# A change to a kernel

A Trainium2 kernel in raw Bass for eight cores. Each change is traced through the code before it is run; then its result is given, and at the end why.

## The inputs

From the reference program:

~~~python
D_MODEL = 1024
BATCH = 1
SEQ = 1024
DEPTH = 1
HY_WIDTH = 768
HY_ORDER = 2
HY_SHORT_CONV = 3
HY_EMB_DIM = 33
HY_FILTER_HIDDEN = 64
HY_FAST_DECAY = 0.3
HY_SLOW_DECAY = 1.5
HY_DECAY_TARGET = 1e-2
HY_MOD_SHIFT = 0.0
HEAD_DIM = 64
HEADS_PER_GROUP = 8
DILATED_GROUPS = ((128, 1), (512, 4), (2048, 16))
N_GROUPS = 3
AT_HEADS = N_GROUPS * HEADS_PER_GROUP
AT_QKV = AT_HEADS * HEAD_DIM
AT_WIDTH = HEADS_PER_GROUP * HEAD_DIM
BAND_BLOCK = 64
NORM_EPS = 1e-6
NEG_INF = -1e30
IN_COLS = 3 * HY_WIDTH + HY_WIDTH + 3 * AT_QKV + AT_WIDTH + 2 * D_MODEL
kernel_name = 'hybrid_hyena_dilated_attn_encoder_block'
_drawn_inputs = setup_inputs
def setup_inputs(seed: int = 0) -> dict:
    key = jax.random.key(seed)
    ks = jax.random.split(key, 20)
    f32 = jnp.float32
    def nrm(k, shape, scale):
        return jax.random.normal(k, shape, f32) * scale
    return {
        'x': nrm(ks[0], (BATCH, SEQ, D_MODEL), 1.0),
        'norm_g': 1.0 + nrm(ks[1], (DEPTH, D_MODEL), 0.05),
        'w_in': nrm(ks[2], (DEPTH, D_MODEL, IN_COLS), D_MODEL ** -0.5),
        'b_in': nrm(ks[3], (DEPTH, IN_COLS), 0.02),
        'conv_w': nrm(ks[4], (DEPTH, HY_SHORT_CONV, 3 * HY_WIDTH), HY_SHORT_CONV ** -0.5),
        'conv_b': nrm(ks[5], (DEPTH, 3 * HY_WIDTH), 0.02),
        'hf_w1': nrm(ks[6], (DEPTH, HY_EMB_DIM, HY_FILTER_HIDDEN), HY_EMB_DIM ** -0.5),
        'hf_b1': nrm(ks[7], (DEPTH, HY_FILTER_HIDDEN), 0.02),
        'hf_w2': nrm(ks[8], (DEPTH, HY_FILTER_HIDDEN, HY_FILTER_HIDDEN), HY_FILTER_HIDDEN ** -0.5),
        'hf_b2': nrm(ks[9], (DEPTH, HY_FILTER_HIDDEN), 0.02),
        'hf_w3': nrm(ks[10], (DEPTH, HY_FILTER_HIDDEN, HY_FILTER_HIDDEN), HY_FILTER_HIDDEN ** -0.5),
        'hf_b3': nrm(ks[11], (DEPTH, HY_FILTER_HIDDEN), 0.02),
        'hf_w4': nrm(ks[12], (DEPTH, HY_FILTER_HIDDEN, HY_ORDER * 2 * HY_WIDTH), 0.02),
        'hf_freq': 1.0 + nrm(ks[13], (DEPTH, HY_FILTER_HIDDEN), 0.05),
        'hy_skip': nrm(ks[14], (DEPTH, HY_ORDER, HY_WIDTH), 0.1),
        'q_norm_g': 1.0 + nrm(ks[15], (DEPTH, HEAD_DIM), 0.05),
        'k_norm_g': 1.0 + nrm(ks[16], (DEPTH, HEAD_DIM), 0.05),
        'w_hy_out': nrm(ks[17], (DEPTH, HY_WIDTH, D_MODEL), HY_WIDTH ** -0.5),
        'w_at_out': nrm(ks[18], (DEPTH, AT_WIDTH, D_MODEL), AT_WIDTH ** -0.5),
        'w_out': nrm(ks[19], (DEPTH, D_MODEL, D_MODEL), D_MODEL ** -0.5),
    }
def setup_inputs(seed=0):
    import zlib
    import numpy as np
    out = dict(_drawn_inputs(seed))
    spreads = {}
    factors = {'hf_b1': 4.566,
     'hf_b2': 4.061,
     'hf_b3': 3.887,
     'q_norm_g': 8.0,
     'k_norm_g': 8.0,
     'hf_freq': 2.681}
    for name, (base, spread) in spreads.items():
        noise = np.random.default_rng([zlib.crc32(name.encode()), seed]).standard_normal(out[name].shape)
        drawn = base * np.exp(spread * noise) if base else spread * noise
        out[name] = jnp.asarray(drawn.astype(out[name].dtype))
    for name, factor in factors.items():
        out[name] = (out[name] * factor).astype(out[name].dtype)
    return out
~~~

## The kernel

This version passes the check below. Parts that the changes do not touch are left out, as marked.

~~~python
from contextlib import ExitStack
import concourse.bass as bass
from concourse import mybir
F32 = mybir.dt.float32
F32R = mybir.dt.float32r
ACT = mybir.ActivationFunctionType
ALU = mybir.AluOpType
CORES = 8
P = 128
D = 1024
S = 1024
KT = D // P
# ... lines 13 to 40 left out
        self.nc, self.at, self.end = nc, start, end
# ... lines 42 to 49 left out
def sems(ctx, nc, *names):
    return [ctx.enter_context(nc.semaphore(n)) for n in names]
class Panels:
    ELEMS = 2048
    def __init__(self, ctx, nc, name, arena, sources, raw, more=None):
# ... lines 55 to 61 left out
        self.loaded = sems(ctx, nc, *[f"{name}_loaded{b}" for b in range(self.n_raw)])
        self.high_done, self.low_done = sems(ctx, nc, f"{name}_high", f"{name}_low")
# ... lines 64 to 69 left out
    def load(self, eng, u):
        b = u % self.n_raw
        if u >= self.n_raw:
            eng.wait_ge(self.low_done, u - self.n_raw + 1)
        src = self.sources[u]
        eng.dma_start(self.raw[b][:].rearrange("p (k n) -> p k n", k=src.shape[1]), src).then_inc(self.loaded[b], 16)
# ... lines 76 to 80 left out
    def low(self, dve, u):
        dve.wait_ge(self.high_done, u + 1)
        dve.tensor_tensor(self.slot(u)[:, 1, :], self.raw[u % self.n_raw][:], self.slot(u)[:, 0, :].bitcast(F32),
                          ALU.subtract).then_inc(self.low_done, 1)
# ... lines 85 to 90 left out
def normalise(nc, ps, keep, arena, io):
# ... lines 92 to 100 left out
    with ExitStack() as ctx:
        x_in = sems(ctx, nc, *[f"x_in{t}" for t in range(RING)])
        gain_in, table_in, rows_clear, rows_ready, cols_full, cols_kept = sems(
            ctx, nc, "gain_in", "table_in", "rows_clear", "rows_ready", "cols_full", "cols_kept")
        squared, mean_done, root_done, rstd_done, scaled, turned, x_high, x_low = sems(
            ctx, nc, "squared", "mean_done", "root_done", "rstd_done", "x_scaled", "x_turned", "x_high", "x_low")
        bank = lambda t: ps[:, 2 * (t % 3):2 * (t % 3) + 2, :].rearrange("p a (k n) -> p (a k) n", n=P)
        with nc.Block() as block:
# ... lines 109 to 159 left out
            def _(dve):
                def mean(t):
                    dve.wait_ge(squared, t + 1)
                    dve.tensor_scalar(stat[:, 1, t:t + 1], stat[:, 0, t:t + 1], 1.0 / D, EPS, ALU.mult, ALU.add).then_inc(mean_done, 1)
# ... lines 164 to 170 left out
                def low(t):
                    _, dst, col = tiles[t]
                    dve.wait_ge(x_high, t + 1)
                    dve.tensor_tensor(dst[1][:, :, col:col + P], bank(t), dst[0][:, :, col:col + P].bitcast(F32),
                                      ALU.subtract).then_inc(x_low, 1)
# ... lines 176 to 212 left out
def hyena_in(nc, ps, keep, arena, io, v_tok, x1_tok):
# ... lines 214 to 226 left out
    with ExitStack() as ctx:
        tok_out = sems(ctx, nc, "tok_out0", "tok_out1")
        proj_done, bank_free, z_clear, z_ready, conv_step, conv_done, turned, tok_ready, gate_ready, mul_done = sems(
            ctx, nc, "proj_done", "bank_free", "z_clear", "z_ready", "conv_step", "conv_done", "turned", "tok_ready",
            "gate_ready", "mul_done")
        mask_in, mlp_clear, mlp_in, mlp_prod, mlp_step, mlp_done = sems(
            ctx, nc, "mask_in", "mlp_clear", "mlp_in", "mlp_prod", "mlp_step", "mlp_done")
        with nc.Block() as block:
# ... lines 235 to 343 left out
            def _(dve):
                def taps(n, out, sources, count):
                    tap = [cols_p[:, n + 18 * j:n + 18 * j + 1] for j in range(3)]
                    shift = cols_p[:, ROW_CONV_B + n:ROW_CONV_B + n + 1]
                    dve.tensor_scalar(out, sources[0], tap[0], shift, ALU.mult, ALU.add).then_inc(conv_step, 1)
                    dve.wait_ge(conv_step, count + 1)
                    dve.scalar_tensor_tensor(out, sources[1], tap[1], out, ALU.mult, ALU.add).then_inc(conv_step, 1)
                    dve.wait_ge(conv_step, count + 2)
                    dve.scalar_tensor_tensor(out, sources[2], tap[2], out, ALU.mult, ALU.add).then_inc(conv_done, 1)
# ... lines 353 to 366 left out
                def mlp_layer(n):
# ... lines 368 to 375 left out
                    next_step(dve.tensor_scalar(arg_x[:], src, cols_p[:, ROW_HF + n:ROW_HF + n + 1], cols_p[:, ROW_HF + 3:ROW_HF + 4],
                                                ALU.add, ALU.mult))
                    next_step(dve.tensor_scalar(turns[:], arg_x[:], INV_2PI, ROUND, ALU.mult, ALU.add))
                    next_step(dve.tensor_scalar(turns[:], turns[:], -ROUND, None, ALU.add))
                    for part in TWO_PI:
                        next_step(dve.scalar_tensor_tensor(arg_x[:], turns[:], -part, arg_x[:], ALU.mult, ALU.add))
# ... lines 382 to 411 left out
def own_inputs(nc, ps, keep, arena, later, io):
# ... lines 413 to 443 left out
    with ExitStack() as ctx:
        [bias_in] = sems(ctx, nc, "row_bias_in")
        eps_ready, qk_full, qk_kept, sq_ready, sum_full, root_ready, recip, normed, row_full, row_kept, gate_done = sems(
            ctx, nc, "eps_ready", "qk_full", "qk_kept", "qk_sq_ready", "qk_sum_full", "qk_root_ready", "qk_recip", "qk_normed",
            "row_full", "row_kept", "gate_done")
        [half_used] = sems(ctx, nc, "half_used")
# ... lines 450 to 459 left out
        with nc.Block() as block:
# ... lines 461 to 555 left out
            def _(dve):
# ... lines 557 to 572 left out
                for job, (kind, n) in enumerate(ROW_JOBS):
# ... lines 574 to 577 left out
                    for i in range(first_row[job], first_row[job + 1]):
                        dst = val[:, i, :] if kind == "v" else gate_of(n)
                        dve.wait_ge(row_full, i + 1)
                        dve.tensor_tensor(dst, ps[:, i % 8, :], bias[:], ALU.add).then_inc(row_kept, 1)
def attention(nc, ps, keep, arena, io, fetch_next):
# ... lines 583 to 592 left out
    with ExitStack() as ctx:
        table_in = sems(ctx, nc, "alibi_in0", "alibi_in1")
        sc_full, sc_ready, neg_ready, exp_done, pt_full, pt_kept, pv_done, rden_ready, o_ready, ot_full, ot_high, ot_low = sems(
            ctx, nc, "sc_full", "sc_ready", "neg_ready", "exp_done", "pt_full", "pt_kept", "pv_done", "rden_ready", "o_ready",
            "ot_full", "ot_high", "ot_low")
        with nc.Block() as block:
# ... lines 599 to 661 left out
            def _(dve):
                def mask_scores(e):
# ... lines 664 to 667 left out
                    dve.tensor_tensor_reduce(sc[:, e % 2, :], ps[:, 2 * (e % 2):2 * (e % 2) + 2, :].rearrange("p a n -> p (a n)"),
                                             table[:, e % 2, :], 0.125, -3e38, ALU.add, ALU.max, stat[:, 0, e:e + 1]).then_inc(sc_ready, 1)
# ... lines 670 to 688 left out
                dve.tensor_tensor(o_low[:].rearrange("p a n -> p (a n)"), ps[:, 0, :], o_high[:].rearrange("p a n -> p (a n)").bitcast(F32),
                                  ALU.subtract).then_inc(ot_low, 1)
# ... lines 691 to 693 left out
class MixInputs:
    def __init__(self, ctx, nc, low, io, v_tok, x1_tok):
# ... lines 696 to 699 left out
        self.folded = low.take("filter_folded", [P, 4, 2, 2, CH])
        self.dec = low.take("decay_chunk", [P, 4, 4, CH])
        self.tapped = low.take("filter_taps", [P, 2, 2, 2, 2, CH])
# ... lines 703 to 712 left out
        self.dft_in, self.w4_in, self.dec_in, self.v_in, self.x1_in = sems(ctx, nc, "dft_in", "w4_in", "dec_in", "v_in", "x1_in")
    def load_dec(self, eng, c):
        eng.dma_start(self.dec[:].rearrange("p a b c -> p (a b c)"), self.io["decay"][c]).then_inc(self.dec_in, 16)
    def load_v(self, eng, c):
        eng.dma_start(self.v[:].rearrange("p j c -> p (j c)"), self.v_tok[c].rearrange("(a b) n -> b a n", b=8)).then_inc(self.v_in, 16)
    def load_x1(self, eng, c):
        eng.dma_start(self.x1[:].rearrange("p j c -> p (j c)"), self.x1_tok[c].rearrange("(a b) n -> b a n", b=8)).then_inc(self.x1_in, 16)
    def load_first(self, eng):
        for d in range(2):
            eng.dma_start(self.w4[64 * d:64 * d + HD], self.io["hf_w4"].rearrange("k (o d c) -> k d o c", o=2, d=2)[:, d]).then_inc(self.w4_in, 16)
        eng.dma_start(self.w4z[0:HD], self.io["w4_zero"]).then_inc(self.w4_in, 16)
        eng.dma_start(self.w4z[HD:HD + 1], self.io["hy_skip"].rearrange("a o c -> a (o c)")).then_inc(self.w4_in, 16)
        self.load_dec(eng, 0)
        eng.dma_start(self.dft[:], self.io["dft"]).then_inc(self.dft_in, 16)
        self.load_v(eng, 0)
        self.load_x1(eng, 0)
        eng.dma_start(self.inv_own1[:], self.io["inv_own1"]).then_inc(self.dft_in, 16)
        eng.dma_start(self.inv_own2[:], self.io["inv_own2"]).then_inc(self.dft_in, 16)
def mix_period(step, k):
    c, b, f, e = k, k + 1, k + 2, k + 3
    def of(n, name, *args):
        if 0 <= n < CHUNKS:
            step(name, n, *args)
    of(c, "last", 0)
    of(c, "last", 1)
    of(f, "filter", 0)
    of(c, "first", 1, 0)
    of(f, "taps", 2)
    of(f, "filter", 1)
    of(c, "first", 1, 1)
    of(f, "taps", 3)
    of(b, "second", 0, 0)
    of(f, "filter", 2)
    of(b, "second", 0, 1)
    of(f, "filter", 3)
    of(b, "inverse", 0)
    of(b, "second", 0, 2)
    of(b, "second", 0, 3)
    of(f, "first", 0, 0)
    of(f, "first", 0, 1)
    of(b, "inverse", 1)
    of(c, "second", 1, 0)
    of(e, "taps", 0)
    of(c, "second", 1, 1)
    for g in range(2):
        of(f, "spectrum", g)
    of(c, "second", 1, 2)
    for g in range(2, 4):
        of(f, "spectrum", g)
    of(c, "second", 1, 3)
    of(e, "taps", 1)
    for g in range(4, 6):
        of(f, "spectrum", g)
    of(c, "own")
    for g in range(6, 8):
        of(f, "spectrum", g)
    of(c, "own_last")
def mix_steps(step):
    step("zero", 0)
    for k in range(-3, CHUNKS):
        mix_period(step, k)
def mix_counts():
    nth, before, seen = {}, {}, {}
    def count(*step):
        before[step] = dict(seen)
        seen[step[0]] = seen.get(step[0], 0) + 1
        nth[step] = seen[step[0]]
    mix_steps(count)
    return nth, lambda name, *step: before[step].get(name, 0)
def hyena_mix(nc, ps, keep, high, mix, panels):
    h_t, x2g = keep["h_t"], keep["x2g"]
    y_high, y_low = keep["y_parts"]
    dft, inv_own1, inv_own2, spectra, ybuf, filt = mix.dft, mix.inv_own1, mix.inv_own2, mix.spectra, mix.ybuf, mix.filt
    v, x1, dec, w4, w4z, tapped, stage_f, folded = mix.v, mix.x1, mix.dec, mix.w4, mix.w4z, mix.tapped, mix.stage_f, mix.folded
    dft_in, w4_in, dec_in, v_in, x1_in = mix.dft_in, mix.w4_in, mix.dec_in, mix.v_in, mix.x1_in
    stage_d = high.take("stage_data", [P, NJ, 2, CH])
    mids = (mix.mid_a, high.take("data_mid_b", [P, NM, CH]))
    mid_t = high.take("data_mid_t", [P, NM, CH])
    back = high.take("data_back", [P, NJ, 2, CH])
    u = high.take("u_chunk", [P, NJ, CH])
    prods = high.take("products", [P, 2, 4, 2 * CH])
    own_rows = high.take("own_rows", [P, 4, P])
    y_own = high.take("y_own", [P, P])
    zero = high.take("zero_taps", [1, 2, HY])
    half = lambda t: slice(64 * t, 64 * t + 64)
    m1 = lambda j, h, t: dft[half(t), j, half(h)]
    m2 = lambda kind, c: dft[:, 8 + kind, half(c)]
    i1 = lambda kind, c, side: dft[half(side), 11 + 2 * kind + c, :]
    i2 = lambda j, h, t: dft[half(t), 15 + j, half(h)]
    QUADS = [(t, h, t if h == 0 else 1 - t) for h in range(2) for t in range(2)]
    flat = lambda ap: ap.rearrange("p a c -> p (a c)") if len(ap.shape) == 3 else ap.rearrange("p a b c -> p (a b c)")
    slots = lambda n: slice(2 * (n % 2), 2 * (n % 2) + 2)
    first_bank = lambda o, n: ((0, 2), (6, 4))[o][n]
    kept = lambda c: slice(0, 2) if c % 2 == 0 else slice(0, 3, 2)
    nth, before = mix_counts()
    y_count = lambda i: 2 * i + (i + 3) // 4
    with ExitStack() as ctx:
        zero_full, zero_ready, taps_full, row_cleared, taps_ready, folded_ready, f_full, f_kept, k_full, k_kept = sems(
            ctx, nc, "zero_full", "zero_ready", "taps_full", "row_cleared", "taps_ready", "folded_ready", "f_full", "f_kept", "k_full",
            "k_kept")
        sent_f = sems(ctx, nc, *[f"sent_f{j}" for j in range(NJ)])
        sent_d = sems(ctx, nc, *[f"sent_d{j}" for j in range(NJ)])
        back_in = sems(ctx, nc, *[f"back_in{j}" for j in range(NJ)])
        d_full, d_kept, x_full, prod_done, y_done, i_full, i_kept, r_full, r_used = sems(
            ctx, nc, "d_full", "d_kept", "x_full", "prod_done", "y_done", "i_full", "i_kept", "r_full", "r_used")
        own_full, own_kept, own_done, y_ready, y_high_done, y_low_done = sems(
            ctx, nc, "own_full", "own_kept", "own_done", "y_ready", "y_high_done", "y_low_done")
        def regroup_class(eng, c, o, n, classes):
            eng.wait_ge(d_kept, nth["first", c, o, n])
            if n == 0 and c:
                eng.wait_ge(x_full, nth["second", c - 1, o, 3])
            for j in range(4 * n, 4 * n + 4):
                if j in classes:
                    eng.dma_start(mids[o][class_rows(j)].rearrange("q m c -> q (m c)"), flat(stage_d[:, j:j + 1])).then_inc(sent_d[j], 16)
        def regroup_time(eng, c, classes):
            eng.wait_ge(i_kept, 2 * c + 2)
            if c:
                eng.wait_ge(r_full, 2 * c)
# ... lines 831 to 836 stand in the diff
                eng.wait_ge(k_full, 8 * c)
            eng.dma_start(filt[class_rows(j)].rearrange("q m o c -> q (m o c)"), flat(stage_f[:, j])).then_inc(sent_f[j], 16)
        with nc.Block() as block:
            @block.sync
            def _(sync):
                def taps(c, n):
                    if n == 3 and c + 1 < CHUNKS:
                        sync.wait_ge(taps_ready, 4 * c + 4)
                        mix.load_dec(sync, c + 1)
                def last(c, n):
                    if n == 1 and c + 1 < CHUNKS:
                        sync.wait_ge(r_used, 2 * c + 2)
                        mix.load_x1(sync, c + 1)
                def first(c, o, n):
                    regroup_class(sync, c, o, n, EVEN)
                    if o == 0 and n == 1 and c + 1 < CHUNKS:
                        sync.wait_ge(d_full, nth["first", c, 0, 1])
                        mix.load_v(sync, c + 1)
                def inverse(c, s):
                    if s == 1:
                        regroup_time(sync, c, EVEN)
                def filter(c, n):
                    regroup_filter(sync, c, n, 2 * n)
                def spectrum(c, g):
                    if c + 1 == CHUNKS and g == 7:
                        sync.wait_ge(k_full, 8 * CHUNKS)
                        for u in range(EARLY):
                            panels.load(sync, u)
                do = dict(taps=taps, last=last, first=first, inverse=inverse, filter=filter, spectrum=spectrum)
                mix_steps(lambda name, *a: do[name](*a) if name in do else None)
            @block.gpsimd
            def _(pool):
                def taps(c, n):
                    at = 4 * c + n
# ... lines 871 to 879 stand in the diff
                    if s == 1:
                        regroup_time(pool, c, ODD)
                def filter(c, n):
                    regroup_filter(pool, c, n, 2 * n + 1)
                do = dict(taps=taps, first=first, inverse=inverse, filter=filter)
                mix_steps(lambda name, *a: do[name](*a) if name in do else None)
            @block.tensor
            def _(pe):
                def zero_taps(c):
                    pe.wait_ge(w4_in, 16 * 4)
                    for n in range(3):
                        last = pe.matmul(ps[0:1, 4 + n, :], h_t[0:HD, 0:1], w4z[0:HD, 512 * n:512 * n + 512], start=True, stop=True)
                    last.then_inc(zero_full, 1)
                def taps(c, n):
                    at = 4 * c + n
                    if at:
                        pe.wait_ge(taps_ready, at)
                    if n == 0 and c:
                        pe.wait_ge(d_kept, nth["first", c - 1, 0, 0])
                    for j in (2 * n, 2 * n + 1):
                        for d in range(2):
                            last = pe.matmul(ps[:, d, (j % 2) * 2 * CH:(j % 2 + 1) * 2 * CH], h_t[half(d), j * P:(j + 1) * P],
                                             w4[half(d), :, c * CH:(c + 1) * CH], start=True, stop=True)
                    last.then_inc(taps_full, 1)
                def filter(c, n):
                    at = 4 * c + n
                    pe.wait_ge(folded_ready, 2 * at + 2)
                    if at:
                        pe.wait_ge(f_kept, at)
                    if n == 0 and c:
                        pe.wait_ge(d_kept, nth["first", c - 1, 0, 1])
                        pe.wait_ge(k_kept, 8 * c)
                        if before("own_last", "filter", c, n):
                            pe.wait_ge(y_ready, before("own_last", "filter", c, n))
                    for j in (2 * n, 2 * n + 1):
                        for t, h, side in QUADS:
                            last = pe.matmul(ps[half(side), 2 + h, (j % 2) * 2 * CH:(j % 2 + 1) * 2 * CH], m1(j, h, t),
                                             folded[half(t), j % 4, h].rearrange("p o c -> p (o c)"), start=True, stop=True)
                    last.then_inc(f_full, 1)
                def spectrum(c, g):
                    if g == 0:
                        for j in range(NJ):
                            pe.wait_ge(sent_f[j], 16 * (c + 1))
                        pe.wait_ge(d_kept, nth["first", c, 0, 1])
                    if g >= 2:
                        pe.wait_ge(k_kept, 8 * c + g - 1)
                    for r in range(2):
                        for side in range(2):
                            last = pe.matmul(ps[half(side), 2 + g % 2, r * 2 * CH:(r + 1) * 2 * CH], m2(2 if side else int(g > 0), r),
                                             filt[:, 2 * g + side].rearrange("p o c -> p (o c)"), start=True, stop=True)
                    last.then_inc(k_full, 1)
                def first(c, o, n):
                    if o:
                        pe.wait_ge(r_used, 2 * c + n + 1)
                    elif n == 0:
                        pe.wait_ge(v_in, 16 * (c + 1))
                        pe.wait_ge(taps_ready, 4 * c + 4)
                    else:
                        pe.wait_ge(f_kept, 4 * c + 4)
                    bank = first_bank(o, n)
                    src = u if o else v
                    for j in range(4 * n, 4 * n + 4):
                        for t, h, side in QUADS:
                            last = pe.matmul(ps[half(side), bank + h, (j % 4) * CH:(j % 4 + 1) * CH], m1(j, h, t), src[half(t), j, :],
                                             start=True, stop=True)
                    last.then_inc(d_full, 1)
                def second(c, o, g):
                    at = nth["second", c, o, g]
                    if g == 0:
                        for j in range(NJ):
                            pe.wait_ge(sent_d[j], 16 * ((nth["first", c, o, 1]) // 2))
                        if o == 0 and c:
                            pe.wait_ge(d_kept, nth["first", c - 1, 1, 1])
                        elif o == 0:
                            pe.wait_ge(zero_ready, 1)
                    if at > 2:
                        pe.wait_ge(prod_done, at - 2)
                    for r in range(2):
                        for side in range(2):
                            out = ps[half(side), 4 + g % 2, r * 2 * CH:(r + 1) * 2 * CH]
                            if g or side:
                                last = pe.matmul(out, m2(2 if side else 1, r), mids[o][:, 4 * g + side:4 * g + side + 3:2, :], start=True, stop=True)
                            else:
                                pe.matmul(out[:, 0:CH], m2(0, r), mids[o][:, 0, :], start=True, stop=True)
                                last = pe.matmul(out[:, CH:2 * CH], m2(1, r), mids[o][:, 2, :], start=True, stop=True)
                    last.then_inc(x_full, 1)
                def inverse(c, s):
                    pe.wait_ge(y_done, y_count(nth["second", c, 0, 2 * s + 1]))
                    if s:
                        pe.wait_ge(i_kept, 2 * c + s)
                    elif c:
                        pe.wait_ge(d_kept, nth["first", c - 1, 1, 0])
                    for r in range(2):
                        for side in range(2):
                            y = ybuf[half(side), 2 * s:2 * s + 2, r, :]
                            out = ps[:, 6 + side, :]
                            if s or side:
                                last = pe.matmul(out, i1(1, r, side), y, start=(r == 0), stop=(r == 1), skip_group_check=True)
                            else:
                                pe.matmul(out[:, 0:CH], i1(0, r, side), y[:, 0, 0:CH], start=(r == 0), stop=(r == 1), skip_group_check=True)
                                pe.matmul(out[:, CH:2 * CH], i1(1, r, side), y[:, 0, CH:2 * CH], start=False, stop=(r == 1), skip_group_check=True)
                                pe.matmul(out[:, 2 * CH:4 * CH], i1(1, r, side), y[:, 1, :], start=False, stop=(r == 1), skip_group_check=True)
                    last.then_inc(i_full, 1)
                def last_product(c, n):
                    bank = (6, 4)[n]
                    if n == 0 and c:
                        pe.wait_ge(own_kept, c)
                    if n == 0:
                        pe.wait_ge(i_kept, before("inverse", "last", c, n))
                    else:
# ... lines 990 to 1003 left out
                    else:
                        pe.wait_ge(d_kept, nth["first", c, 1, 0])
                    for r in range(2):
                        for g in range(4):
                            for side in range(2):
                                out = ps[32 * g:32 * g + 32, 6 + side, 0:2 * CH]
                                y = ybuf[half(side), g, r, :]
                                if g or side:
                                    last = pe.matmul(out, inv_own1[half(side), 2 + r, :], y, start=(r == 0), stop=(r == 1), skip_group_check=True)
                                else:
                                    pe.matmul(out[:, 0:CH], inv_own1[half(0), r, :], y[:, 0:CH], start=(r == 0), stop=(r == 1), skip_group_check=True)
                                    pe.matmul(out[:, CH:2 * CH], inv_own1[half(0), 2 + r, :], y[:, CH:2 * CH], start=False, stop=(r == 1),
                                              skip_group_check=True)
                    last.then_inc(own_full, 1)
                def own_last(c):
                    pe.wait_ge(own_kept, c + 1)
                    pe.wait_ge(k_kept, before("spectrum", "own_last", c))
                    if c:
                        pe.wait_ge(y_ready, c)
                    for b in range(4):
                        last = pe.matmul(ps[:, 2, 0:P], own_rows[:, b, :], inv_own2[:, b, :], start=(b == 0), stop=(b == 3))
                    last.then_inc(own_done, 1)
                do = dict(zero=zero_taps, taps=taps, filter=filter, spectrum=spectrum, first=first, second=second, inverse=inverse,
                          last=last_product, own=own, own_last=own_last)
                pe.wait_ge(dft_in, 16 * 3)
                mix_steps(lambda name, *a: do[name](*a) if name in do else None)
            @block.scalar
            def _(act):
                def filter(c, n):
                    at = 4 * c + n
                    act.wait_ge(f_full, at + 1)
                    if c:
                        for j in (2 * n, 2 * n + 1):
                            act.wait_ge(sent_f[j], 16 * c)
                    act.activation(stage_f[:, 2 * n:2 * n + 2].rearrange("p j h o c -> p h j (o c)"),
                                   ps[:, 2:4, :].rearrange("p h (j n) -> p h j n", j=2), ACT.Copy).then_inc(f_kept, 1)
                def spectrum(c, g):
                    act.wait_ge(k_full, 8 * c + g + 1)
                    if c and g == 0:
                        act.wait_ge(prod_done, nth["second", c - 1, 0, 3])
                    if c >= 2:
                        act.wait_ge(prod_done, nth["second", c - 2, 1, g // 2])
                    act.activation(spectra[:, kept(c), g // 2, :, (g % 2) * CH:(g % 2 + 1) * CH].rearrange("p o r c -> p r o c"),
                                   ps[:, 2 + g % 2, :].rearrange("p (r o c) -> p r o c", r=2, o=2), ACT.Copy).then_inc(k_kept, 1)
                def first(c, o, n):
                    at = nth["first", c, o, n]
                    act.wait_ge(d_full, at)
                    if at > 2:
                        for j in range(4 * n, 4 * n + 4):
                            act.wait_ge(sent_d[j], 16 * ((at - 1) // 2))
                    act.activation(stage_d[:, 4 * n:4 * n + 4].rearrange("p j h c -> p h j c"),
                                   ps[:, first_bank(o, n):first_bank(o, n) + 2, :].rearrange("p h (j c) -> p h j c", j=4), ACT.Copy).then_inc(d_kept, 1)
                def inverse(c, s):
                    act.wait_ge(i_full, 2 * c + s + 1)
                    if s == 0 and c:
                        for j in range(NJ):
                            act.wait_ge(back_in[j], 16 * c)
                    act.activation(mid_t[:, 8 * s:8 * s + 8].rearrange("p (m h) c -> p h m c", h=2),
                                   ps[:, 6:8, :].rearrange("p h (m c) -> p h m c", m=4), ACT.Copy).then_inc(i_kept, 1)
                def own(c):
                    act.wait_ge(own_full, c + 1)
                    if c:
                        act.wait_ge(own_done, c)
                    act.activation(own_rows[:].rearrange("p (h a) n -> p h (a n)", h=2), ps[:, 6:8, 0:2 * CH], ACT.Copy).then_inc(own_kept, 1)
                def own_last(c):
                    act.wait_ge(y_ready, c + 1)
                    act.activation(y_high[:, c, :], y_own[:], ACT.Copy).then_inc(y_high_done, 1)
                    if c + 2 == CHUNKS:
                        panels.high(act, 0)
                do = dict(filter=filter, spectrum=spectrum, first=first, inverse=inverse, own=own, own_last=own_last)
                mix_steps(lambda name, *a: do[name](*a) if name in do else None)
            @block.vector
            def _(dve):
                def zero_taps(c):
                    dve.wait_ge(zero_full, 1)
                    dve.tensor_tensor(zero[0:1].rearrange("p o c -> p (o c)"), ps[0:1, 4:7, :].rearrange("p a n -> p (a n)"),
                                      w4z[HD:HD + 1], ALU.add).then_inc(zero_ready, 1)
                def taps(c, n):
                    at = 4 * c + n
                    if n == 0:
                        dve.wait_ge(dec_in, 16 * (c + 1))
                    dve.wait_ge(taps_full, at + 1)
                    if at >= 2:
                        dve.wait_ge(folded_ready, 2 * at - 2)
                    t = tapped[:, n % 2]
                    op = dve.tensor_tensor(t.rearrange("p d j o c -> p (d j) o c"), ps[:, 0:2, :].rearrange("p d (j o c) -> p (d j) o c", j=2, o=2),
                                           dec[:, n].unsqueeze(2).to_broadcast([P, 4, 2, CH]), ALU.mult)
                    if n:
                        op.then_inc(taps_ready, 1)
                    else:
                        op.then_inc(row_cleared, 1)
                        dve.wait_ge(row_cleared, c + 1)
# ... lines 1096 to 1101 stand in the diff
                    dve.wait_ge(x_full, at)
                    if g == 0:
                        dve.wait_ge(k_kept, 8 * c + 8)
                    if at > 2:
                        dve.wait_ge(y_done, y_count(at - 2))
                    prod = prods[:, at % 2]
                    dve.tensor_tensor(prod.rearrange("p (x k) n -> p x k n", x=2),
                                      ps[:, 4 + g % 2, :].rearrange("p (x n) -> p x n", x=2).unsqueeze(2).to_broadcast([P, 2, 2, 2 * CH]),
                                      spec.unsqueeze(1).to_broadcast([P, 2, 2, 2 * CH]), ALU.mult).then_inc(prod_done, 1)
                    dve.wait_ge(prod_done, at)
                    if g == 0 and before("own", "second", c, o, g):
                        dve.wait_ge(own_full, before("own", "second", c, o, g))
                    if before("inverse", "second", c, o, 0):
                        dve.wait_ge(i_full, before("inverse", "second", c, o, 0))
                    dve.tensor_tensor(ybuf[:, g, 0], prod[:, 0], prod[:, 3], ALU.subtract).then_inc(y_done, 1)
                    dve.tensor_tensor(ybuf[:, g, 1], prod[:, 1], prod[:, 2], ALU.add).then_inc(y_done, 1)
                    if g == 0:
                        dve.wait_ge(y_done, y_count(at) - 1)
                        dve.tensor_copy(ybuf[0:1, 0, :, 0:CH], prod[0:1, 0:4:3, 0:CH]).then_inc(y_done, 1)
                def last_product(c, n):
                    if n == 0:
                        dve.wait_ge(x1_in, 16 * (c + 1))
                        if c:
                            dve.wait_ge(d_full, nth["first", c - 1, 1, 1])
                    dve.wait_ge(r_full, 2 * c + n + 1)
                    pairs = lambda ap: ap[:, 4 * n:4 * n + 4, :].rearrange("p (a b) c -> p b a c", b=2)
                    bank = (6, 4)[n]
                    dve.tensor_tensor(pairs(u), ps[:, bank:bank + 2, 0:2 * CH].rearrange("p b (a c) -> p b a c", a=2), pairs(x1),
                                      ALU.mult).then_inc(r_used, 1)
                def own_last(c):
                    dve.wait_ge(own_done, c + 1)
                    if c:
                        dve.wait_ge(y_low_done, c)
                    dve.tensor_tensor(y_own[:], ps[:, 2, 0:P], x2g[:, c, :], ALU.mult).then_inc(y_ready, 1)
                    dve.wait_ge(y_high_done, c + 1)
                    dve.tensor_tensor(y_low[:, c, :], y_own[:], y_high[:, c, :].bitcast(F32), ALU.subtract).then_inc(y_low_done, 1)
                    if c + 2 == CHUNKS:
                        panels.low(dve, 0)
                do = dict(zero=zero_taps, taps=taps, second=second, last=last_product, own_last=own_last)
                mix_steps(lambda name, *a: do[name](*a) if name in do else None)
EARLY = 4
def out_panels(w_at, w_hy, w_out):
    return [columns(w, 0, D, k, k + 2) for w in (w_at, w_hy, w_out) for k in range(0, w.shape[0] // P, 2)]
def merge(nc, ps, keep, panels, arena, io, out):
    ident, mix = keep["sq"][:, 0, :], keep["mix"]
    m_high, m_low = [arena.take(f"merged_{n}", [P, KT, P], F32R) for n in ("high", "low")]
    parts = {"at": keep["o_parts"], "hy": keep["y_parts"], "out": (m_high, m_low)}
    merged = arena.take("merged", [P, D])
    branch = arena.take("branch", [P, D])
    x_own = arena.take("x_own", [P, D])
    N_U = len(panels.sources)
    jobs = [("at", 0, PAIRS // 2), ("hy", PAIRS // 2, HYT // 2), ("out", PAIRS // 2 + HYT // 2, KT // 2)]
    with ExitStack() as ctx:
        x_in, product_done, panel_used, at_gated, hy_gated, merged_ready, turned, m_high_done, m_low_done, o_ready, stored = sems(
            ctx, nc, "x_own_in", "up_done", "up_panel_used", "at_gated", "hy_gated", "merged_ready", "m_turned", "m_high_done",
            "m_low_done", "o_ready", "stored")
        with nc.Block() as block:
            @block.sync
            def _(sync):
                for u in range(EARLY, N_U):
                    panels.load(sync, u)
                sync.dma_start(x_own[:], io["x_ext"][OWN:OWN + P, :]).then_inc(x_in, 16)
                sync.wait_ge(o_ready, 1)
                sync.dma_start(out, x_own[:]).then_inc(stored, 16)
                sync.wait_ge(stored, 16)
            @block.tensor
            def _(pe):
                for n, (name, first, count) in enumerate(jobs):
                    if name == "out":
                        pe.wait_ge(merged_ready, 1)
                        for k in range(KT):
                            last = pe.transpose(ps[:, 6 + k // 4, (k % 4) * P:(k % 4 + 1) * P], merged[:, k * P:(k + 1) * P], ident)
                        last.then_inc(turned, 1)
                        pe.wait_ge(m_low_done, 1)
                    for i in range(count):
                        pe.wait_ge(panels.low_done, first + i + 1)
                        for kk in range(2):
                            for wp, xp in SPLIT:
                                for h in range(2):
                                    last = pe.matmul(ps[:, 2 * n + h, :], parts[name][xp][:, 2 * i + kk, :],
# ... lines 1182 to 1195 left out
            def _(dve):
# ... lines 1197 to 1207 left out
                dve.tensor_tensor(merged[:], merged[:], branch[:], ALU.add).then_inc(merged_ready, 1)
                panels.low(dve, jobs[2][1] + 1)
                dve.wait_ge(m_high_done, 1)
                dve.tensor_tensor(m_low[:].rearrange("p k n -> p (k n)"), ps[:, 6:8, :].rearrange("p a n -> p (a n)"),
                                  m_high[:].rearrange("p k n -> p (k n)").bitcast(F32), ALU.subtract).then_inc(m_low_done, 1)
# ... lines 1213 to 1216 left out
                dve.tensor_tensor(x_own[:], bank(2), x_own[:], ALU.add).then_inc(o_ready, 1)
def program(nc, io, out):
# ... lines 1219 to 1222 left out
    with ExitStack() as ctx:
        ps = ctx.enter_context(nc.psum_tensor("psum", [P, 8, 512], F32))
# ... lines 1225 to 1236 left out
        keep["panels"] = Panels(ctx, nc, "win", main, in_panels(io["w_in"]), 2, Arena(nc, end_in, end))
        after = main.at
# ... lines 1239 to 1251 left out
        mix = MixInputs(ctx, nc, low, io, v_tok, x1_tok)
# ... lines 1253 to 1255 left out
        panels = Panels(ctx, nc, "wout", last, sources, len(sources) - 1)
# ... lines 1257 to 1396 left out
~~~

## The check

Each version is built for the chip and then run in the instruction-level simulator with its race detector on. The run must end, and the outputs must be finite and agree with the reference within bounds. A version can fail by a data race, a semaphore race, a deadlock, NaN or inf, wrong values, a read of memory that it has not written, or a refusal by the build. The simulator fills memory that was never written with NaN and refuses most reads of bytes that still belong to an earlier tile. The race detector takes semaphore waits and drains, with what follows from them, as order. Queue order serves between TensorE's matmuls and transposes, except in the row-tile case below; on another engine it does not order a compute instruction's write after an earlier compute instruction's read, whatever the distance. It also counts as data races, when nothing orders them, two engines on one PSUM bank and 32-partition quadrant, reads included; two matmuls from different row tiles of one tiling mode into one bank and quadrant; and two Pool instructions in which different Q7 cores both read or both write the same 16 partitions, the cores being counted from each operand's start partition. A wait on an engine's compute instruction covers its earlier compute instructions. Most reads of SBUF or PSUM bytes last written under another tensor's name are refused, padding included.

## Change 1, to the kernel above

~~~diff
--- before.py
+++ after.py
@@ -831,6 +831,9 @@
             for j in range(NJ):
                 if j in classes:
                     eng.dma_start(flat(back[:, j:j + 1]), mid_t[class_rows(j)].rearrange("q m c -> q (m c)")).then_inc(back_in[j], 16)
+        def fold(eng, n, h, op):
+            eng.tensor_tensor(folded[:, slots(n), h].rearrange("p j o c -> p j (o c)"), tapped[:, n % 2, 0].rearrange("p j o c -> p j (o c)"),
+                              tapped[:, n % 2, 1].rearrange("p j o c -> p j (o c)"), op).then_inc(folded_ready, 1)
         def regroup_filter(eng, c, n, j):
             eng.wait_ge(f_kept, 4 * c + n + 1)
             if n == 0 and c:
@@ -871,9 +874,7 @@
                     pool.wait_ge(taps_ready, at + 1)
                     if at >= 2:
                         pool.wait_ge(f_full, at - 1)
-                    for h, op in ((0, ALU.add), (1, ALU.subtract)):
-                        pool.tensor_tensor(folded[:, slots(n), h].rearrange("p j o c -> p j (o c)"), tapped[:, n % 2, 0].rearrange("p j o c -> p j (o c)"),
-                                           tapped[:, n % 2, 1].rearrange("p j o c -> p j (o c)"), op).then_inc(folded_ready, 1)
+                    fold(pool, n, 0, ALU.add)
                 def first(c, o, n):
                     regroup_class(pool, c, o, n, ODD)
                 def inverse(c, s):
@@ -1096,6 +1097,10 @@
                         if c == 0:
                             dve.wait_ge(zero_ready, 1)
                         dve.tensor_copy(t[0:1, 0, 0], zero[0:1, :, c * CH:(c + 1) * CH]).then_inc(taps_ready, 1)
+                    dve.wait_ge(taps_ready, at + 1)
+                    if at >= 2:
+                        dve.wait_ge(f_full, at - 1)
+                    fold(dve, n, 1, ALU.subtract)
                 def second(c, o, g):
                     at = nth["second", c, o, g]
                     spec = spectra[:, (1 + c % 2) if o else 0, g]
~~~

### Trace

1. The diff, hunk by hunk.
 - Hunk 1: new helper `fold(eng, n, h, op)`. It reads `tapped[:, n % 2, 0]` and `[.., 1]`, writes `folded[:, slots(n), h]`, and increments `folded_ready` by 1 from whichever engine it is given.
 - Hunk 2: Pool `taps` now issues only the h=0 add, where it formerly issued both h=0 and h=1.
 - Hunk 3: Vector `taps` gains waits on `taps_ready` at+1 and `f_full` at-1, then the h=1 subtract.

2. Operands of the helper. `slots(n)` is slices 0:2 or 2:4 of `folded` [P,4,2,2,CH]; `tapped[:, n % 2, 0]` gives two j slots of 2*CH. Shapes match the old expression, both inputs are SBUF and whole-partition, and Vector may run an SBUF `tensor_tensor` subtract. All names (`folded`, `tapped`, `slots`, `folded_ready`) are bound in `hyena_mix`, and `slots` is defined before `fold`. Legality holds.

3. Does Vector's fold read complete taps? For n=0 the last writer is the `tensor_copy` with `.then_inc(taps_ready, 1)`; for n=1..3 it is the product itself. `dve.wait_ge(taps_ready, at + 1)` waits on exactly that count, and one increment occurs per at, all from Vector. The read after write is ordered by that line.

4. Does Vector's fold overwrite `folded` h=1 while TensorE reads it? At at=2, slots 0:2 were read by filter 0. The line `dve.wait_ge(f_full, at - 1)` waits for f_full 1, which is filter 0. At at=4 it waits for 3, which is filter 2. The `f_full` increments all come from TensorE in order, so this write after read is covered.

5. Could the new `f_full` wait hang? Per chunk the step order is taps 0, taps 1, filter 0, taps 2, filter 1, taps 3, filter 2, filter 3. Vector at=2 needs filter 0, which precedes taps 2 in the step list; at=3 needs filter 1, again before; at=5 needs f_full 4, the last filter of chunk 0, also before. Filter 0 needs `folded_ready` 2, from folds 0 or 1, issued earlier. No cycle appears.

6. Who now increments `folded_ready`? Pool once and Vector once per at. The waits are unchanged: TensorE `pe.wait_ge(folded_ready, 2 * at + 2)` and Vector `dve.wait_ge(folded_ready, 2 * at - 2)` for at >= 2. Can a count be filled by the wrong increments?
 - Can Pool get ahead? Pool's fold 1 waits `taps_ready` 2, raised by Vector's product 1, issued after Vector's fold 0. A wait on an engine's compute instruction covers its earlier compute instructions, so Pool cannot pass Vector.
 - Can Vector get ahead? At at=0 Vector raises `taps_ready` to 1 and folds h=1. TensorE taps 1 waits only `taps_ready` 1. Vector taps 1 waits `taps_full` 2; at=1 skips both `folded_ready` and `f_full`. It raises `taps_ready` to 2 and folds again. Nothing in this chain waits for Pool's fold 0.

7. Consequence at filter 0: `folded_ready` reaches 2 by Vector 0 + Pool 0, or by Vector 0 + Vector 1. In the second case TensorE reads `folded[half(t), j % 4, 0]` with Pool's add 0 unfinished. The same 2 satisfies Vector's wait at taps 2, after which the product overwrites `tapped[:, 0]` while Pool may still read it.

8. Does the pattern persist? At a middle trip, at=5, Vector's taps wait needs 8. Supposing all folds through 3 are finished, the count is 8; Vector 4 and Vector 5 make 10, the value filter 4 waits for, with Pool 4 missing. Vector's fold 5 also waits `f_full` 4, which is filter 3 and says nothing of Pool 4. At the last trip, at=4*CHUNKS-1, no further Vector fold follows, so the final target 2*at+2 needs every increment; the earlier ones do not.

9. Does timing close it? The Trainium skill puts a two-input Pool `tensor_tensor` at about twice Vector's time, and the engines are unsynchronized, so no rule places Pool's increment before Vector's next one.

10. Weighing. Operands, the `f_full` guard and progress hold. The fault is `folded_ready`: two engines increment it without order, and from its first wait, the value 2 at filter 0, different increments can meet it. The unordered accesses to `folded` and `tapped` in step 7 are consequences of that wait and depend on the schedule, while the ambiguity of the count is present on every schedule. The forecast is a semaphore race, with a data race as the nearest alternative.

Verdict before the run: it fails with a semaphore race (chance of passing: 4 in 100).

### Result

The version failed with a semaphore race.

~~~text
SemaphoreRace: DVE (I-7331) increments semaphore 190:folded_ready from 2 to 3 and is not ordered after PE (I-4923)'s wait for it >= 2, which can be met by Pool (I-4667) (incremented it to 2) and also by this update: on hardware the wait may pass after either.
~~~

## Trying a fix

Step 7 holds the fault: `folded_ready` 190's wait for 2 is TensorE's (I-4923), the update to 2 Pool's (I-4667), and 2 to 3 Vector's (I-7331), its second fold there. Each folding engine needs its own count, and both readers of the shared count must wait on both.

~~~diff
--- before.py
+++ after.py
@@ -808,7 +808,7 @@
     y_count = lambda i: 2 * i + (i + 3) // 4
     with ExitStack() as ctx:
-        zero_full, zero_ready, taps_full, row_cleared, taps_ready, folded_ready, f_full, f_kept, k_full, k_kept = sems(
-            ctx, nc, "zero_full", "zero_ready", "taps_full", "row_cleared", "taps_ready", "folded_ready", "f_full", "f_kept", "k_full",
-            "k_kept")
+        zero_full, zero_ready, taps_full, row_cleared, taps_ready, folded_ready, diff_ready, f_full, f_kept, k_full, k_kept = sems(
+            ctx, nc, "zero_full", "zero_ready", "taps_full", "row_cleared", "taps_ready", "folded_ready", "diff_ready", "f_full", "f_kept",
+            "k_full", "k_kept")
         sent_f = sems(ctx, nc, *[f"sent_f{j}" for j in range(NJ)])
         sent_d = sems(ctx, nc, *[f"sent_d{j}" for j in range(NJ)])
@@ -834,5 +834,5 @@
         def fold(eng, n, h, op):
             eng.tensor_tensor(folded[:, slots(n), h].rearrange("p j o c -> p j (o c)"), tapped[:, n % 2, 0].rearrange("p j o c -> p j (o c)"),
-                              tapped[:, n % 2, 1].rearrange("p j o c -> p j (o c)"), op).then_inc(folded_ready, 1)
+                              tapped[:, n % 2, 1].rearrange("p j o c -> p j (o c)"), op).then_inc((folded_ready, diff_ready)[h], 1)
         def regroup_filter(eng, c, n, j):
             eng.wait_ge(f_kept, 4 * c + n + 1)
@@ -905,5 +905,6 @@
                 def filter(c, n):
                     at = 4 * c + n
-                    pe.wait_ge(folded_ready, 2 * at + 2)
+                    pe.wait_ge(folded_ready, at + 1)
+                    pe.wait_ge(diff_ready, at + 1)
                     if at:
                         pe.wait_ge(f_kept, at)
@@ -1086,5 +1087,6 @@
                     dve.wait_ge(taps_full, at + 1)
                     if at >= 2:
-                        dve.wait_ge(folded_ready, 2 * at - 2)
+                        dve.wait_ge(folded_ready, at - 1)
+                        dve.wait_ge(diff_ready, at - 1)
                     t = tapped[:, n % 2]
                     op = dve.tensor_tensor(t.rearrange("p d j o c -> p (d j) o c"), ps[:, 0:2, :].rearrange("p d (j o c) -> p (d j) o c", j=2, o=2),
~~~

Pool alone now raises `folded_ready` and Vector alone `diff_ready`, once per `at`, so `at + 1` on both names exactly the folds that filter `at` reads. Before a product, `at - 1` on both covers the folds that last read its `tapped` slot, Vector's own included. The risks are one more semaphore, numbered near 190 where 256 exist, and a miscounted wait; every awaited fold comes earlier in the step list, so a hang is unlikely. Chance of passing: 93 in 100.

The patched version passed the check.

The run confirms that the split counts pass the check; the patched version was not run on a chip. It cures the fault and gives up nothing of the change. "both readers of the shared count must wait on both" is false for Vector: PE's filter `at - 2`, with both waits, precedes taps `at` in its queue, so `taps_full` at `at + 1` already covers those folds. Vector's two waits add no order. "Each folding engine needs its own count" is too strict: a shared count would also be safe if each later increment were ordered after the increments that the wait counted.

## Why change 1 failed

The deciding rule: an increment that the wait did not count, and that can stand in for one it counted, must be ordered after the wait, or after the increments that the wait counted. Vector's second fold is ordered after neither PE's wait nor Pool's first fold. Before the change Pool issued both folds, so one engine made every increment and each total stood for a fixed set of folds. A chip could be harmed (not run): the engines synchronize only through semaphores, so PE could read `folded` with Pool's add unfinished.

The trace in hindsight. The forecast was right. Steps 6 and 7 decided it. One clause is false: step 8 says that the targets before the final one do not need every increment, but the last filter of each chunk (`at` = 3, 7 and so on) does. PE's `taps` for the next chunk follows that filter in its queue, and Vector's next fold waits for that `taps` through `taps_full`, so no Vector fold can stand in for Pool's there. The other filters keep the ambiguity, so the verdict is untouched. The recounts hold: 8 and 10 at `at` = 5, and a final target equal to all increments. The result settles step 9's doubt: Pool's increment came first in this run, yet the version was refused. Step 7's possible early read of `folded` and overwrite of `tapped` are absent from the patched version: PE's filter waits on both `folded_ready` and `diff_ready`, and that orders Vector's product too, through `taps_full`.

To carry over. When part of a job moves to another engine but keeps incrementing the same semaphore, check for each wait whether either engine's next increment can stand in for the other engine's missing one. The old thresholds were sound because one engine's queue ordered the increments; with two engines, unless the wait needs every increment that can have landed by then, that order has to come from waits, or each engine needs its own count.
